# A change to a kernel

A Trainium2 kernel in Tile. Each change is traced through the code before it is run; then its result is given, and at the end why.

## The inputs

From the reference program:

~~~python
D_MODEL = 1024
BATCH = 1
SEQ = 2048
DEPTH = 1
CHUNK = 64
D_MLSTM = D_MODEL // 2
D_POOL = D_MODEL - D_MLSTM
N_HEADS = 4
HEAD_DIM = D_MLSTM // N_HEADS
CONV_WIDTH = 4
POOL_WINDOWS = (2, 4, 8, 16)
N_POOL_GROUPS = len(POOL_WINDOWS)
POOL_GROUP_DIM = D_POOL // N_POOL_GROUPS
N_EXPERT_GROUPS = 4
EXPERTS_PER_GROUP = 8
N_EXPERTS = N_EXPERT_GROUPS * EXPERTS_PER_GROUP
TOP_K = 2
D_EXPERT = D_MODEL // 2
MOE_BLOCK = 128
EPS = 1e-6
COL_U = 0
COL_V = COL_U + D_MLSTM
COL_O = COL_V + D_MLSTM
COL_I = COL_O + D_MLSTM
COL_F = COL_I + N_HEADS
COL_P = COL_F + N_HEADS
IN_COLS = COL_P + D_POOL
kernel_name = "hybrid_mlstm_pool_hmoe_block"
_drawn_inputs = setup_inputs
def setup_inputs(seed: int = 0) -> dict:
    key = jax.random.key(seed)
    ks = jax.random.split(key, 28)
    L = DEPTH
    def nrm(k, shape, scale):
        return jax.random.normal(k, shape, jnp.float32) * scale
    return {
        'x': nrm(ks[0], (BATCH, SEQ, D_MODEL), 1.0),
        'c': nrm(ks[1], (BATCH, D_MODEL), 1.0),
        'ada_w': nrm(ks[2], (L, D_MODEL, 6 * D_MODEL), D_MODEL ** -0.5),
        'ada_b': nrm(ks[3], (L, 6 * D_MODEL), 0.02),
        'norm1_g': 1.0 + nrm(ks[4], (L, D_MODEL), 0.02),
        'w_in': nrm(ks[5], (L, D_MODEL, IN_COLS), D_MODEL ** -0.5),
        'conv_w': nrm(ks[6], (L, CONV_WIDTH, D_MLSTM), CONV_WIDTH ** -0.5),
        'conv_b': nrm(ks[7], (L, D_MLSTM), 0.02),
        'w_q': nrm(ks[8], (L, N_HEADS, HEAD_DIM, HEAD_DIM), HEAD_DIM ** -0.5),
        'w_k': nrm(ks[9], (L, N_HEADS, HEAD_DIM, HEAD_DIM), HEAD_DIM ** -0.5),
        'b_igate': nrm(ks[10], (L, N_HEADS), 0.1),
        'b_fgate': jnp.linspace(3.0, 6.0, N_HEADS, dtype=jnp.float32)[None, :] + nrm(ks[11], (L, N_HEADS), 0.1),
        'mlstm_norm_g': 1.0 + nrm(ks[12], (L, D_MLSTM), 0.02),
        'mlstm_skip': 1.0 + nrm(ks[13], (L, D_MLSTM), 0.1),
        'w_pool': nrm(ks[14], (L, N_POOL_GROUPS, POOL_GROUP_DIM, POOL_GROUP_DIM), POOL_GROUP_DIM ** -0.5),
        'b_pool': nrm(ks[15], (L, D_POOL), 0.02),
        'pool_scale': 1.0 + nrm(ks[16], (L, D_POOL), 0.1),
        'w_out': nrm(ks[17], (L, D_MODEL, D_MODEL), D_MODEL ** -0.5),
        'norm2_g': 1.0 + nrm(ks[18], (L, D_MODEL), 0.02),
        'w_router_group': nrm(ks[19], (L, D_MODEL, N_EXPERT_GROUPS), D_MODEL ** -0.5),
        'b_router_group': nrm(ks[20], (L, N_EXPERT_GROUPS), 0.01),
        'w_router_expert': nrm(ks[21], (L, D_MODEL, N_EXPERTS), D_MODEL ** -0.5),
        'b_router_expert': nrm(ks[22], (L, N_EXPERTS), 0.01),
        'w_expert_gate': nrm(ks[23], (L, N_EXPERTS, D_MODEL, D_EXPERT), D_MODEL ** -0.5),
        'w_expert_up': nrm(ks[24], (L, N_EXPERTS, D_MODEL, D_EXPERT), D_MODEL ** -0.5),
        'w_expert_down': nrm(ks[25], (L, N_EXPERTS, D_EXPERT, D_MODEL), D_EXPERT ** -0.5),
        'final_g': 1.0 + nrm(ks[26], (D_MODEL,), 0.02),
    }
def setup_inputs(seed=0):
    import zlib
    import numpy as np
    out = dict(_drawn_inputs(seed))
    spreads = {}
    factors = {'b_igate': 200.0,
     'mlstm_norm_g': 3.791,
     'b_pool': 3.513,
     'b_router_group': 14.089,
     'b_router_expert': 15.047,
     'final_g': 21.64,
     'norm2_g': 2.682}
    for name, (base, spread) in spreads.items():
        noise = np.random.default_rng([zlib.crc32(name.encode()), seed]).standard_normal(out[name].shape)
        drawn = base * np.exp(spread * noise) if base else spread * noise
        out[name] = jnp.asarray(drawn.astype(out[name].dtype))
    for name, factor in factors.items():
        out[name] = (out[name] * factor).astype(out[name].dtype)
    return out
~~~

## The kernel

This version passes the check below. Parts that the changes do not touch are left out, as marked.

~~~python
from contextlib import ExitStack
import concourse.bass as bass
import concourse.tile as tile
from concourse import mybir
from concourse.bass import ds
from concourse._compat import with_exitstack
F32 = mybir.dt.float32
F32R = mybir.dt.float32r
BF16 = mybir.dt.bfloat16
I32 = mybir.dt.int32
AF = mybir.ActivationFunctionType
OP = mybir.AluOpType
AX = mybir.AxisListType
PSUM = bass.MemoryType.PSUM
DRAM = bass.MemoryType.DRAM
P = 128
T = 2048
D = 1024
DM = 512
NH = 4
DH = 128
EPS = 1e-6
NE = 32
NGR = 4
EPG = 8
DE = 512
KT = D // P
CH = 512
NT = CH // P
NC = T // CH
CAP = T
FAR = 1.0e38
COL_U, COL_V, COL_O, COL_I, COL_P = 0, 512, 1024, 1536, 1544
WINDOWS = (2, 4, 8, 16)
# ... lines 35 to 41 stand in the diff
    return bass.AP(tensor=ap.tensor, offset=ap.offset, ap=[[0, parts], [1, n]])
@with_exitstack
def body(ctx, tc, x, c, ada_w, ada_b, norm1_g, w_in, conv_w, conv_b, w_q, w_k, b_igate, b_fgate,
         mlstm_norm_g, mlstm_skip, w_pool, b_pool, pool_scale, w_out, norm2_g, w_rg, b_rg, w_re, b_re,
         w_eg, w_eu, w_ed, final_g, out):
    nc = tc.nc
    V, S, G, PE, SP = nc.vector, nc.scalar, nc.gpsimd, nc.tensor, nc.sync
    x2 = x.rearrange("b s d -> (b s) d")
    o2 = out.rearrange("b s d -> (b s) d")
    dram = ctx.enter_context(tc.tile_pool(name="dram", bufs=1, space=DRAM))
    acc = dram.tile([T, D], F32, name="acc")
    h2d = dram.tile([T, D], F32, name="h2d")
    table = dram.tile([NE * CAP, 2], F32, name="table")
    const = ctx.enter_context(tc.tile_pool(name="const", bufs=1))
    ident = const.tile([P, P], F32, name="ident")
    V.memset(ident, 1.0)
    G.affine_select(ident, ident, pattern=[[-1, P]], compare_op=OP.is_equal, fill=0.0, base=0, channel_multiplier=1)
# ... lines 59 to 62 left out
    G.iota(base_e, pattern=[[CAP, NE]], base=0, channel_multiplier=0, allow_small_or_imprecise_dtypes=True)
# ... lines 64 to 72 left out
    rank_at = [0] * NE
    for at, n, first_rank, step in ((slice(0, 2), 2, NE - 1, -1), (slice(2, NE, 2), NE // 2 - 1, NE // 2 - 1, 1),
                                    (slice(NE - 1, NE), 1, 0, 1), (slice(3, NE - 1, 4), NE // 4 - 1, 1, 1),
                                    (slice(5, NE, 4), NE // 4 - 1, NE // 2 - 2, -1)):
        rank_at[at] = [first_rank + step * i for i in range(n)]
        for b in range(NB):
            G.iota(place[:, b, at], pattern=[[step, n]], base=first_rank, channel_multiplier=0,
                   allow_small_or_imprecise_dtypes=True)
    def full_at(q):
# ... lines 82 to 89 stand in the diff
        tok = slots[:, b, 0, cols]
        pin(V.tensor_scalar(gix[b][:, cols], tok, float(T - 1), None, op0=OP.min))
        pin(V.tensor_copy(six[b][:, cols], tok))
    hx = ctx.enter_context(tc.tile_pool(name="hx", bufs=1))
    sel = const.tile([P, 2, NE], F32, name="sel")
# ... lines 95 to 99 left out
    cnt_p = const.tile([1, NE], I32, name="cnt_p")
# ... lines 101 to 105 left out
    def rsqrt(pool, v, shape, name, pin=lambda i: i):
# ... lines 107 to 109 left out
        for _ in range(3):
            pin(V.scalar_tensor_tensor(t, v, -0.5, y, op0=OP.mult, op1=OP.mult))
            pin(V.tensor_tensor(t, t, y, op=OP.mult))
            pin(V.scalar_tensor_tensor(y, t, 1.5, y, op0=OP.add, op1=OP.mult))
        return y
    def split(hi, lo, src, lo_eng=None):
        i = S.activation(hi, src, AF.Copy)
        j = (lo_eng or V).tensor_tensor(lo, src, hi.bitcast(F32), op=OP.subtract)
# ... lines 118 to 124 stand in the diff
            return self.pools[self.of_tag.get(tag, 2)].tile(shape, dtype, name=name, tag=tag, bufs=bufs)
    class Banks:
        pool = None
        def tile(self, shape, dtype, name, tag=None, bufs=1):
            return self.pool.tile(shape, dtype, name=name, tag=tag or name, bufs=bufs) if self.pool else big(shape)
    wb, ps = Tiles(), Banks()
# ... lines 131 to 133 left out
    raws, units, xgs, loads, gathers, scats = {}, {}, {}, [], [], []
    def load(e):
        if e >= NE:
            return
        q = nc.values_load((ids if e > 1 else first_ids)[0:1, e:e + 1], engines=(mybir.EngineType.SP,), min_val=0,
                           max_val=NE - 1)
        eg, eu = (a[ds(q, 1)].rearrange("a p j n -> (a p) j n") for a in (egw, euw))
        ed = edw[ds(q, 1)].rearrange("a p s n -> (a p) s n")
        for m, src in enumerate((eg, eu)):
            for h in range(2):
                raw = hx.tile([P, 4, 512], F32, name="eraw", tag="h", bufs=4)
                loads.append(SP.dma_start(raw, src[:, h * 4:h * 4 + 4, :]))
                raws[e, m, 2 * h], raws[e, m, 2 * h + 1] = raw[:, 0:2, :], raw[:, 2:4, :]
                yield
        for q in range(4):
            raw = hx.tile([P, 1, D], F32, name="eraw", tag="whi" if q < 2 else "wlo", bufs=2)
# ... lines 150 to 156 stand in the diff
        if e >= NE:
# ... lines 158 to 170 stand in the diff
        if e >= NE:
            return
        xg = xgs[e, 1] if b == 2 else hx.tile([P, D], F32, name="xg", tag=f"wraw{b}") if e or b else \
            wb.tile([P, D], F32, name="xg", tag="elo03")
        r = T if e or b else T - CH
        at = bass.IndirectOffsetOnAxis(ap=at_of(gix, gix_0, e, b)[0:n], axis=0)
        gathers.append(keep(G.indirect_dma_start(out=xg[0:n], out_offset=None, in_=h2d[0:r, :], bounds_check=r - 1,
                                                 oob_is_err=False, in_offset=at)))
        xgs[e, b] = xg
    def gather_further(e):
        if e < NE and full_at(e):
            gather(e, 1)
        elif e < NE and half_at(e):
            gather(e, 1, SR)
    def x_t(e, b):
        xg = xgs[e, b]
        n = "" if b == 0 else "i"
        xh = wb.tile([P, KT, P], F32R, name="xh" + n, bufs=1)
        xl = wb.tile([P, KT, P], F32R, name="xl" + n, bufs=1)
        for q in range(2):
            p_ = ps.tile([P, 4, P], F32, name="pxt", tag="pxt", bufs=2)
            for j in range(4):
                PE.transpose(p_[:, j, :], xg[:, q * 4 + j::KT], ident)
            s = slice(q * 4, q * 4 + 4)
            keep(S.activation(xh[:, s, :], p_, AF.Copy))
            keep(V.tensor_tensor(xl[:, s, :], p_, xh[:, s, :].bitcast(F32), op=OP.subtract))
        return xh, xl
    def mm3(out_, ah, al, bh, bl, first, last):
# ... lines 199 to 226 stand in the diff
        def turn(self, h):
            p_ = ps.tile([P, 2, P], F32, name="pat", bufs=1)
            for j in range(2):
                PE.transpose(p_[:, j, :], self.a[:, (2 * h + j) * P:(2 * h + j + 1) * P], ident)
            s = slice(2 * h, 2 * h + 2)
            keep(S.activation(self.ah[:, s, :], p_, AF.Copy))
            keep(V.tensor_tensor(self.al[:, s, :], p_, self.ah[:, s, :].bitcast(F32), op=OP.subtract))
        def down(self, k, hf):
            if hf not in self.py:
                self.py[hf] = ps.tile([P, 512], F32, name=f"py{hf}", bufs=1)
            hi, lo = units[self.e, 2, k]
            cs = slice(hf * 512, hf * 512 + 512)
# ... lines 239 to 245 stand in the diff
        def add(self):
            at = bass.IndirectOffsetOnAxis(ap=at_of(six, six_0, self.e, self.b), axis=0)
            with ExitStack() as order:
                if not (self.e or self.b):
                    order.enter_context(tc.issue_after(scats[-1].ins))
                keep(G.indirect_dma_start(out=acc[:, :], in_=self.y, in_offset=None, bounds_check=T - 1,
                                          oob_is_err=False, out_offset=at, compute_op=OP.add))
    class Half:
        def __init__(self, e, b, at, within):
            self.e, self.b, self.at, self.within = e, b, at, within
            self.xs = wb.tile([P, KT, P], F32R, name="xs", tag="xhi", bufs=1)
            self.y = wb.tile([SR, D], F32, name="ys", tag="xli", bufs=1)
            self.a = self.y[:, 512:1024]
            self.pus, self.py, self.as_ = {}, {}, None
        def turn_x(self, i):
            p_ = ps.tile([P, 4, SR], F32, name="pxs", tag="pxt", bufs=2)
            for j in range(4):
                PE.transpose(p_[:, j, :], xgs[self.e, self.b][0:SR, i * 4 + j::KT], ident[0:SR, 0:SR])
            s = slice(i * 4, i * 4 + 4)
            keep(S.activation(self.xs[:, s, 0:SR], p_, AF.Copy))
            keep(V.tensor_tensor(self.xs[:, s, SR:P], p_, self.xs[:, s, 0:SR].bitcast(F32), op=OP.subtract))
        def mm2(self, out_, a, bh, bl, first, last):
            PE.matmul(out_, a, bh, start=first, stop=False)
            PE.matmul(out_, a, bl, start=False, stop=last)
        def added(self, out_, p_):
            keep(S.activation(out_, p_[SR:P, :], AF.Copy))
            keep(V.tensor_tensor(out_, p_[0:SR, :], out_, op=OP.add))
        def gate(self):
            self.pg = ps.tile([P, DE], F32, name="pgs", tag="py0", bufs=1)
            for k in range(KT):
                hi, lo = units[self.e, 0, k // 2]
                self.mm2(self.pg, self.xs[:, k, :], hi[:, k % 2, :], lo[:, k % 2, :], k == 0, k == KT - 1)
        def silu(self):
            for h in range(2):
                cs = slice(h * 256, h * 256 + 256)
                self.added(self.a[:, cs], self.pg[:, cs])
            for h in range(2):
                cs = slice(h * 256, h * 256 + 256)
                keep(S.activation(self.a[:, cs], self.a[:, cs], AF.Silu))
        def up(self, h, k0=0, k1=KT):
            if k0 == 0:
                self.pus[h] = ps.tile([P, 256], F32, name="pu", bufs=2)
            cs = slice(h * 256, h * 256 + 256)
            for k in range(k0, k1):
                hi, lo = units[self.e, 1, k // 2]
                self.mm2(self.pus[h], self.xs[:, k, :], hi[:, k % 2, cs], lo[:, k % 2, cs], k == 0, k == KT - 1)
        def gated(self, h):
            cs = slice(h * 256, h * 256 + 256)
            t_ = self.y[:, cs]
            self.added(t_, self.pus[h])
            keep(V.tensor_tensor(self.a[:, cs], self.a[:, cs], t_, op=OP.mult))
        def turn(self, h):
            if self.as_ is None:
                self.as_ = wb.tile([P, 4, P], F32R, name="ahl", tag="ah", bufs=1) if self.within else \
                    hx.tile([P, 4, P], F32R, name="ahl", tag="wraw1")
            p_ = ps.tile([P, 2, SR], F32, name="pas", tag="pat", bufs=1)
            for j in range(2):
                PE.transpose(p_[:, j, :], self.a[:, (2 * h + j) * P:(2 * h + j + 1) * P], ident[0:SR, 0:SR])
            s = slice(2 * h, 2 * h + 2)
            keep(S.activation(self.as_[:, s, 0:SR], p_, AF.Copy))
            keep(V.tensor_tensor(self.as_[:, s, SR:P], p_, self.as_[:, s, 0:SR].bitcast(F32), op=OP.subtract))
        def down(self, k, hf):
            if hf not in self.py:
                self.py[hf] = ps.tile([P, 512], F32, name="pys", tag=f"py{hf}", bufs=1)
            hi, lo = units[self.e, 2, k]
            cs = slice(hf * 512, hf * 512 + 512)
            self.mm2(self.py[hf], self.as_[:, k, :], hi[:, 0, cs], lo[:, 0, cs], k == 0, k == 3)
        def weigh(self, hf):
            cs = slice(hf * 512, hf * 512 + 512)
            self.added(self.y[:, cs], self.py[hf])
            keep(V.scalar_tensor_tensor(self.y[:, cs], self.y[:, cs], gts[self.b][0:SR, self.e:self.e + 1],
                                        gate_f[0:SR, cs], op0=OP.mult, op1=OP.mult))
        def add(self):
            keep(G.indirect_dma_start(out=acc[:, :], in_=self.y, in_offset=None, bounds_check=T - 1, oob_is_err=False,
                                      out_offset=bass.IndirectOffsetOnAxis(ap=self.at[0:SR, self.e:self.e + 1], axis=0),
                                      compute_op=OP.add))
# ... lines 322 to 327 stand in the diff
        A.gated(0)
        after("up0")
        A.up(1, 0, KT // 2)
        A.turn(0)
        A.up(1, KT // 2, KT)
        A.gated(1)
        after("up1")
        for hf in range(2):
            A.down(0, hf)
        A.turn(1)
        after("turn")
        for hf in range(2):
            A.down(1, hf)
        after("down")
        for k in (2, 3):
            for hf in range(2):
                A.down(k, hf)
        for hf in range(2):
            A.weigh(hf)
        if e < NE - 1:
            A.add()
        return A.y
    def half_core(e, b, after=lambda m: None):
        H = Half(e, b, six[b], True)
        for i in range(2):
            H.turn_x(i)
        H.gate()
        after("silu")
        H.silu()
        H.up(0)
        H.gated(0)
        after("up0")
        H.up(1, 0, KT // 2)
        H.turn(0)
        H.up(1, KT // 2, KT)
        H.gated(1)
        after("up1")
        H.down(0, 0)
        H.down(1, 0)
        H.turn(1)
        H.down(0, 1)
        H.down(1, 1)
        after("turn")
        for hf in range(2):
            for k in (2, 3):
                H.down(k, hf)
            H.weigh(hf)
        after("down")
        if e < NE - 1:
            H.add()
# ... lines 378 to 384 stand in the diff
        after("gate")
        A.gate(KT // 2, KT)
        A.silu()
        H.gate()
        after("silu")
        A.up(0)
        A.gated(0)
        H.silu()
        A.up(1, 0, KT // 2)
        A.turn(0)
        A.up(1, KT // 2, KT)
        A.gated(1)
        after("up0")
        H.up(0, 0, KT // 2)
# ... lines 399 to 407 stand in the diff
        A.weigh(0)
        after("turn")
        for k in range(2):
            A.down(k, 1)
        H.turn(1)
        for k in (2, 3):
            A.down(k, 1)
        A.weigh(1)
        A.add()
        after("down")
        for hf in range(2):
            for k in range(4):
                H.down(k, hf)
            H.weigh(hf)
        H.add()
    lst = const.tile([1, 2 * NE + 1], I32, name="llist")
    def late_blocks(lp):
        nb = lp.tile([1, NE], F32, name="lnb")
        inc = lp.tile([1, NE], F32, name="linc")
        one = lp.tile([1, NE], F32, name="lone")
        jj = lp.tile([1, NE], F32, name="ljj")
# ... lines 429 to 435 stand in the diff
                if half_at(q) == half_at(r[0]) and full_at(q) == full_at(r[0]) and (len(r) == 1 or q - r[-1] == r[1] - r[0]):
                    r.append(q)
                    break
            else:
                runs.append([q])
# ... lines 441 to 445 left out
        for b in range(1, CAP // P):
            for r, at in runs if b < NB else [(None, slice(0, NE))]:
                if r and b == 1 and full_at(r[0]):
                    continue
                least = P + SR if r and b == 1 and half_at(r[0]) else b * P
                keep(V.scalar_tensor_tensor(nb[:, at], cnts[0:1, at], float(least), nb[:, at], op0=OP.is_gt, op1=OP.add))
                yield
        keep(V.tensor_tensor_scan(inc, one, nb, 0.0, op0=OP.mult, op1=OP.add))
        yield
        end, before = slice(NE - 1, NE), slice(NE - 2, NE - 1)
        keep(V.tensor_scalar(ej[:, 0:1], inc[:, end], 0.0, None, op0=OP.is_gt))
        yield
        for b in range(NB):
            keep(V.scalar_tensor_tensor(nb[:, end], cnts[0:1, end], float(b * P), nb[:, end], op0=OP.is_gt, op1=OP.add))
            yield
        keep(V.scalar_tensor_tensor(inc[:, end], nb[:, end], ej[:, 0:1], inc[:, before], op0=OP.mult, op1=OP.add))
        yield
        keep(V.tensor_scalar(jj, base_e[0:1, :], 1.0 / CAP, None, op0=OP.mult))
# ... lines 464 to 466 left out
        keep(V.tensor_reduce(ej, le, axis=AX.X, op=OP.add))
# ... lines 468 to 477 left out
        keep(V.tensor_tensor(nb, nb, one, op=OP.add))
# ... lines 479 to 488 left out
        keep(V.tensor_reduce(jj, le, axis=AX.X, op=OP.add))
        yield
        keep(V.tensor_tensor(bj, bj, jj, op=OP.subtract))
# ... lines 492 to 499 left out
    lt = actx_l.enter_context(tc.tile_pool(name="lt", bufs=2, side="right"))
    small = actx_l.enter_context(tc.tile_pool(name="small", bufs=2, side="right"))
    psa = actx_l.enter_context(tc.tile_pool(name="ps", bufs=4, space=PSUM))
# ... lines 503 to 507 left out
    with ExitStack() as actx:
        wl = actx.enter_context(tc.tile_pool(name="wl", bufs=1, side="right"))
        actx_e = ctx.enter_context(ExitStack())
        wk = actx_e.enter_context(tc.tile_pool(name="wk", bufs=2))
        ca = actx_e.enter_context(tc.tile_pool(name="ca", bufs=1))
        def x1_tile(name, t):
            return (lt if t % NT > 1 else wl).tile([P, D], F32, name=name, tag="x1", bufs=2)
# ... lines 515 to 624 left out
        raw_q, unit_q, again = [], [], []
# ... lines 626 to 640 left out
        def prepare():
            raw, left = raw_q.pop(0)
            if -8 <= left < -4:
                hi = wb.tile(list(raw.shape), F32R, name="whi", tag=f"ehi1{left + 8}")
                lo = wb.tile(list(raw.shape), F32R, name="wlo", tag=f"elo1{left + 8}")
            else:
                hi = hx.tile(list(raw.shape), F32R, name="whi", tag="whi", bufs=2)
                lo = hx.tile(list(raw.shape), F32R, name="wlo", tag="wlo", bufs=2)
# ... lines 649 to 677 left out
        def in_v(ch, vh, ifc):
            w = 264 if vh == 0 else 256
            pb = [big([P, w]) for _ in range(NT)]
            for kh in range(2):
                hi, lo = next_unit()
# ... lines 683 to 693 left out
        def in_w(evac):
            pb = [big([P, CH]) for _ in range(2)]
            for kh in range(2):
                hi, lo = next_unit()
# ... lines 698 to 714 left out
        def out_w(ch, hf, tiles, ss, need_y, kept):
            cs = slice(hf * 512, hf * 512 + 512)
# ... lines 717 to 719 left out
            for n, kk in enumerate((2, 3, 0, 1)):
                if n == 2:
                    need_y()
                hi, lo = kept.pop(0) if kept else next_unit()
# ... lines 724 to 741 left out
            for t in tiles:
# ... lines 743 to 747 left out
                    x1s[ch, t] = x1_tile("x1", t)
                x1 = x1s[ch, t]
# ... lines 750 to 770 left out
            def parts(j, hf):
                hh, hl = hhs[j // HK][:, j % HK, :], hls[j // HK][:, j % HK, :]
                if ch:
                    V.tensor_copy(hh, hf)
                    V.tensor_tensor(hl, hf, hh.bitcast(F32), op=OP.subtract)
                else:
                    b = B1[:, j:j + 1]
                    first(V.tensor_scalar(hh, hf, b, None, op0=OP.add))
                    first(V.scalar_tensor_tensor(hl, hf, b, hh.bitcast(F32), op0=OP.add, op1=OP.subtract))
# ... lines 780 to 1165 left out
        def first_place():
            vals = small.tile([P, 1, NE], F32, name="fvals", tag="cand", bufs=1)
            t_ = small.tile([P, NE], F32, name="fpick", tag="pick", bufs=1)
            e0 = small.tile([P, 2], F32, name="e0", bufs=1)
# ... lines 1170 to 1234 left out
        def rank():
            t_ = lt.tile([NE, 4 + NB, NE], F32, name="key", tag="t2k", bufs=2)
# ... lines 1237 to 1301 left out
        for _ in range(KT):
            next(a1)
        for _ in range(3):
            next(b1)
        for _ in a1:
            pass
        for _ in range(KT):
            next(h0)
        for _ in range(KT - 3):
# ... lines 1311 to 1317 left out
        for _ in b1:
            pass
        for _ in range(HK):
            next(h0)
        ahead(2)
        for _ in h0:
# ... lines 1324 to 1326 left out
        for w in (w_q, w_k):
            t_ = lt.tile([P, NH, DH], F32, name="wqk", tag="t2k", bufs=2)
# ... lines 1329 to 1332 left out
        for w in wqk:
# ... lines 1334 to 1336 left out
            t_ = wk.tile([P, NH, P], F32, name="wqkt", tag="t2k2", bufs=2)
# ... lines 1338 to 1354 left out
        first(V.tensor_tensor(bps, bp, pscl, op=OP.mult))
# ... lines 1356 to 1365 left out
        G.affine_select(pen, pen, pattern=[[1, P]], compare_op=OP.is_ge, fill=1.0e30, base=0, channel_multiplier=-1)
        upper = lt.tile([P, P], BF16, name="upper", bufs=1)
        V.memset(upper, 1.0)
        G.affine_select(upper, upper, pattern=[[1, P]], compare_op=OP.is_gt, fill=0.0, base=0, channel_multiplier=-1)
# ... lines 1370 to 1374 left out
        G.iota(i128, pattern=[[1, P]], base=0, channel_multiplier=0, allow_small_or_imprecise_dtypes=True)
        i32m = i128[:, 0:NE]
        iott = lt.tile([P, T // P], F32, name="iott", bufs=1)
        G.iota(iott, pattern=[[P, T // P]], base=0, channel_multiplier=1, allow_small_or_imprecise_dtypes=True)
# ... lines 1379 to 1390 left out
        for ch in range(NC):
# ... lines 1392 to 1435 left out
            def need_y():
# ... lines 1437 to 1442 left out
                if ch == NC - 1:
                    actx_e.close()
                    wb.pools[0] = mctx.enter_context(tc.tile_pool(name="w0", reuse_waits="tile", bufs=1))
# ... lines 1446 to 1457 left out
            if ch == NC - 1:
                for _ in first_load:
                    pass
                for m in range(2):
                    split_w(0, m)
                for _ in range(4):
                    next(second_load)
# ... lines 1465 to 1468 left out
        gather(0, 1)
        with tc.issue_after(gathers[-1].ins):
            for _ in last_scatter[0]:
                pass
        fetch_slots()
    with mctx:
        wb.pools[1] = mctx.enter_context(tc.tile_pool(name="w1", reuse_waits="tile", bufs=1))
        x0 = x_t(0, 0)
        split_w(0, 2)
        for _ in second_load:
            pass
        with tc.issue_after(last_logits[0].ins):
            core(0, 0, x0)
        actx_l.close()
        cm = wb.pools[2] = mctx.enter_context(tc.tile_pool(name="cm", reuse_waits="tile", bufs=1, side="right"))
        ps.pool = mctx.enter_context(tc.tile_pool(name="psm", reuse_waits="tile", bufs=2, space=PSUM))
        late = late_blocks(cm)
        dyn = slice(1, NE)
        def turn_slots():
            tb = of_order["tb"]
            tp = ps.tile([P, 2, NB * NE], F32, name="ptb", tag="pat", bufs=1)
# ... lines 1490 to 1493 left out
            tp = of_order["tp"].rearrange("p v (b e) -> p b v e", b=NB)
            keep(V.tensor_copy(slots[:, :, :, dyn], tp[:, :, :, dyn]))
            indices(0, dyn, keep)
        six_h = cm.tile([P, NE], I32, name="six_h")
# ... lines 1498 to 1504 stand in the diff
        def fetch_rows(t_):
            r = len(rows_) * P
            SP.dma_start(t_, acc[r:r + P, :])
            rows_.append(t_)
        def squares(xs, name="ssf"):
            ss = cm.tile([P, len(xs)], F32, name=name, bufs=2)
            for i, x_ in enumerate(xs):
                jf = hx.tile([P, D], BF16, name="jf", tag="wraw0")
# ... lines 1513 to 1527 left out
        def norm_rows(*tiles, eng=V):
            for j in tiles:
                scaled(rows_[j], roots_of[j // 4 * 4], j % 4, eng)
                SP.dma_start(o2[j * P:(j + 1) * P, :], rows_[j])
# ... lines 1532 to 1539 stand in the diff
            keep(G.indirect_dma_start(out=x_, out_offset=None, in_=acc[:, :], bounds_check=T - 1, oob_is_err=False,
                                      in_offset=bass.IndirectOffsetOnAxis(ap=gix[b][:, q:q + 1], axis=0)))
        def add_again(b):
            keep(V.tensor_tensor(again[b], again[b], last_y[b], op=OP.add))
        def store_again(b):
            q = NE - 1
            return keep(G.indirect_dma_start(out=o2, out_offset=bass.IndirectOffsetOnAxis(ap=six[b][:, q:q + 1], axis=0),
# ... lines 1547 to 1559 stand in the diff
                        fetch_rows(hx.tile([P, D], F32, name="xf", tag=tag, bufs=2))
                for i in range(2):
                    room_again(i)
                    fetch_again(i)
            elif (b, m) == (0, "down"):
                norm_squares(0)
            elif (b, m) == (0, "end"):
                norm_roots(0)
                norm_rows(0, 1, 2, 3)
                norm_squares(4)
            elif (b, m) == (1, "silu"):
                norm_squares(8)
            elif (b, m) == (1, "up0"):
                norm_roots(4)
                norm_rows(5, eng=G)
                norm_rows(4)
            elif (b, m) == (1, "up1"):
                norm_rows(6)
                norm_rows(7, eng=G)
            elif (b, m) == (1, "turn"):
                add_again(0)
                norm_squares(12)
            elif (b, m) == (1, "down"):
# ... lines 1583 to 1619 stand in the diff
                    gather(1, 0)
                elif e == 0 and m == "up0":
                    place_further()
                if e == NE - 4 and m == "silu":
                    for _ in late:
# ... lines 1625 to 1690 stand in the diff
        fetch_again(2)
        lds, (cnt,) = nc.values_load_multi_w_load_instructions(cnt_p[0:1, NE - 1:NE], min_val=0, max_val=CAP,
                                                               bass_reorder=False)
        for i in lds:
            if i.ins.engine != mybir.EngineType.SP:
                keep(i)
        firsts = []
        def rest(m):
            if m == "silu":
                again[3] = squares([again[i] for i in range(2)], "ssa")
                norm_roots(12)
                norm_rows(8, 10)
                norm_rows(13, 15, eng=G)
            elif m == "up0":
                again[3] = roots(again[3], 2, "rsa")
            elif m == "up1":
                norm_rows(12)
            elif m == "turn":
                norm_rows(14)
                for i in range(2):
                    scaled(again[i], again[3], i, (V, G)[i])
            elif m == "down":
                stored = [store_again(b) for b in range(2)]
                tc.declare_no_dep(stored[1].ins, stored[0].ins, reason="an expert has a token once")
                firsts.extend(stored)
        with tc.If(cnt > 2 * P) as much:
            with tc.If(cnt > 2 * P + SR) as more:
                y = core(NE - 1, 2, x_t(NE - 1, 2), rest)
                keep(V.tensor_tensor(again[2], again[2], y, op=OP.add))
            with more.Else():
                y = half_core(NE - 1, 2, rest)
                keep(V.tensor_tensor(again[2][0:SR], again[2][0:SR], y, op=OP.add))
            scaled(again[2], roots(squares([again[2]], "ssc"), 1, "rsc"), 0)
            stored = store_again(2)
            for i in firsts:
                tc.declare_no_dep(stored.ins, i.ins, reason="an expert has a token once")
# ... lines 1727 to 1729 left out
        for _ in late:
            pass
    n_late = nc.values_load(lst[0:1, 2 * NE:2 * NE + 1], min_val=0, max_val=NE)
    with tc.If(n_late > 0):
        with ExitStack() as lctx:
            lb = lctx.enter_context(tc.tile_pool(name="lb", bufs=1))
            lw = lctx.enter_context(tc.tile_pool(name="lw", bufs=2))
            ps = lctx.enter_context(tc.tile_pool(name="psl", bufs=1, space=PSUM))
# ... lines 1738 to 1743 left out
            with tc.For_i(0, n_late, 1) as j:
                qv = nc.values_load(lst[0:1, ds(j, 1)], engines=(mybir.EngineType.SP,), min_val=0, max_val=NE - 1)
                ev = nc.values_load(ids[0:1, ds(qv, 1)], engines=(mybir.EngineType.SP,), min_val=0, max_val=NE - 1)
                bv = nc.values_load(lst[0:1, ds(j + NE, 1)], engines=(mybir.EngineType.SP,), min_val=0,
                                    max_val=CAP // P - 1)
# ... lines 1749 to 1759 left out
                xh = lb.tile([P, KT, P], F32R, name="lxh")
                xl = lb.tile([P, KT, P], F32R, name="lxl")
# ... lines 1762 to 1768 left out
                def part(src, k, n):
                    raw = lw.tile([P, 1, 512], F32, name="lraw")
                    SP.dma_start(raw, src[ds(ev, 1), :, k * 512:(k + 1) * 512].rearrange("a p n -> p a n"))
                    hi = lw.tile([P, 512], F32R, name="lhi")
                    lo = lw.tile([P, 512], F32R, name="llo")
# ... lines 1774 to 1776 left out
                for m, src in enumerate((wgr, wur)):
                    for k in range(KT):
                        hi, lo = part(src, k, 512)
# ... lines 1780 to 1788 left out
                ah = lb.tile([P, 4, P], F32R, name="lah")
                al = lb.tile([P, 4, P], F32R, name="lal")
# ... lines 1791 to 1793 left out
                for hf in range(2):
                    cs = slice(hf * 512, hf * 512 + 512)
                    py = ps.tile([P, 512], F32, name="lpy")
                    for k in range(4):
                        hi, lo = part(wdr, 2 * k + hf, 512)
# ... lines 1799 to 1805 left out
        with ExitStack() as fctx:
            fp = fctx.enter_context(tc.tile_pool(name="fp", reuse_waits="tile", bufs=3))
# ... lines 1808 to 1811 left out
                xt_ = fp.tile([P, n, D], F32, name="xf", bufs=4)
# ... lines 1813 to 1827 left out
def kernel(**inputs):
# ... lines 1829 to 1835 left out
    for name in _INS:
        a = _np.ascontiguousarray(inputs[name])
        arrays[f"in_{name}_dram"] = a
        args.append(nc.dram_tensor(f"in_{name}_dram", a.shape, _mybir.dt.from_np(a.dtype), kind="ExternalInput").ap())
    for i, (shape, dtype) in enumerate(_OUTS):
        dt = _mybir.dt.from_np(_np.dtype(dtype))
        args.append(nc.dram_tensor(f"out_{i}_dram", shape, dt, kind="ExternalOutput").ap())
# ... lines 1843 to 1846 left out
~~~

## The check

Each version is built for the chip and then run in the instruction-level simulator with its race detector on. The run must end, and the outputs must be finite and agree with the reference within bounds. A version can fail by a data race, a semaphore race, a deadlock, NaN or inf, wrong values, a read of memory that it has not written, or a refusal by the build. The simulator fills memory that was never written with NaN and refuses most reads of bytes that still belong to an earlier tile. Tile gives a tile its slot at its first write; tiles of one tag take their slots in the order in which the code first writes them, while other ready work may be reordered; a deadlock over slots is found when the kernel is built.

## Change 1, to the kernel above

~~~diff
--- before.py
+++ after.py
@@ -35,7 +35,7 @@
 HALO = 15
 NB = 3
 SR = P // 2
-N_FULL, N_HALF, OPEN_HALF, OPEN_NONE = 4, 9, 6, 16
+N_FULL, N_HALF = 4, 9
 def bc(ap, shape):
     return ap.to_broadcast(shape)
 def row_ap(ap, n, parts=P):
@@ -82,8 +82,6 @@
         return q == 0 or rank_at[q] < N_FULL
     def half_at(q):
         return N_FULL <= rank_at[q] < N_FULL + N_HALF
-    def open_at(q):
-        return q != NE - 1 and (rank_at[q] < OPEN_HALF or N_FULL + N_HALF <= rank_at[q] < OPEN_NONE or q == 0)
     ecol = const.tile([P, 1], F32, name="ecol")
     G.iota(ecol, pattern=[[0, 1]], base=0, channel_multiplier=1, allow_small_or_imprecise_dtypes=True)
     def indices(b, cols, pin=lambda i: i):
@@ -118,7 +116,7 @@
         return i, j
     class Tiles:
         pools = {}
-        of_tag = {f"{a}{b}": 0 for a in ("ehi", "elo") for b in ("00_0", "01_0", "02", "03", "10", "11", "12", "13")}
+        of_tag = {f"{a}{m}{q}": 0 for a in ("ehi", "elo") for m in range(2) for q in range(4)}
         of_tag.update({t: 1 for t in ("xh", "xl", "act", "ah", "al", *(f"{a}2{q}" for a in ("ehi", "elo") for q in range(4)))})
         def tile(self, shape, dtype, name, tag=None, bufs=1):
             tag = tag or name
@@ -150,7 +148,7 @@
             loads.append(SP.dma_start(raw, ed[:, q:q + 1, :]))
             raws[e, 2, q] = raw
             yield
-    on_pool = {False: ((1, 1), (2, 1), (2, 3)), True: ((0, 1), (0, 3), (1, 1), (1, 3), (2, 1), (2, 3))}
+    on_pool = ((0, 1), (0, 3), (1, 1), (1, 3), (2, 1), (2, 3))
     def keep(i):
         return tc.keep_in_program_order(i) if ps.pool else i
     def split_w(e, m, qs=range(4)):
@@ -158,13 +156,21 @@
             return
         n, w = (2, 512) if m < 2 else (1, 1024)
         for q in qs:
-            n_ = f"{m}{q}_{e % 2}" if m == 0 and q < 2 else f"{m}{q}"
-            hi = wb.tile([P, n, w], F32R, name="ehi", tag="ehi" + n_)
-            lo = wb.tile([P, n, w], F32R, name="elo", tag="elo" + n_)
-            i, j = split(hi, lo, raws[e, m, q], G if (m, q) in on_pool[e == 0] else V)
+            hi = wb.tile([P, n, w], F32R, name="ehi", tag=f"ehi{m}{q}")
+            lo = wb.tile([P, n, w], F32R, name="elo", tag=f"elo{m}{q}")
+            i, j = split(hi, lo, raws[e, m, q], G if e == 0 and (m, q) in on_pool else V)
             keep(i)
             keep(j)
             units[e, m, q] = hi, lo
+    def coming(e0):
+        further = (part for e in range(e0 + 1, NE) for part in load(e))
+        for e in range(e0, NE):
+            for m in range(3):
+                for q in range(4):
+                    split_w(e, m, (q,))
+                    if m == 2 or q % 2:
+                        next(further, None)
+                    yield
     def at_of(tiles, tile_0, e, b):
         return tiles[b][:, e:e + 1] if e or b else tile_0
     def gather(e, b, n=P):
@@ -199,28 +205,36 @@
         PE.matmul(out_, ah, bh, start=first, stop=False)
         PE.matmul(out_, ah, bl, start=False, stop=False)
         PE.matmul(out_, al, bh, start=False, stop=last)
+    def mm_all(out_, xh, xl, parts, k0, k1):
+        for k in range(k0, k1):
+            hi = parts(k)[0]
+            PE.matmul(out_, xh[:, k, :], hi, start=k == 0, stop=False)
+            PE.matmul(out_, xl[:, k, :], hi, start=False, stop=False)
+        for k in range(k0, k1):
+            PE.matmul(out_, xh[:, k, :], parts(k)[1], start=False, stop=k == KT - 1)
     class Block:
-        def __init__(self, e, b, x):
-            self.e, self.b, (self.xh, self.xl) = e, b, x
-            self.pg = ps.tile([P, DE], F32, name="pg", bufs=1)
-            self.a = wb.tile([P, DE], F32, name="act", bufs=1)
-            self.ah = wb.tile([P, 4, P], F32R, name="ah", bufs=1)
-            self.al = wb.tile([P, 4, P], F32R, name="al", bufs=1)
+        def __init__(self, e, b, x, beside=False):
+            self.e, self.b, self.x = e, b, x
+            self.n = "i" if beside else ""
+            self.pg = None
+            self.a = wb.tile([P, DE], F32, name="act", tag="act" + self.n)
+            self.ah = wb.tile([P, 4, P], F32R, name="ah", tag="ah" + self.n)
+            self.al = wb.tile([P, 4, P], F32R, name="al", tag="al" + self.n)
             self.pus, self.py, self.y = {}, {}, None
+        def turn_x(self, i):
+            if i == 0:
+                self.x = x_t(self.e, self.b)
         def gate(self, k0=0, k1=KT):
-            for k in range(k0, k1):
-                hi, lo = units[self.e, 0, k // 2]
-                mm3(self.pg, self.xh[:, k, :], self.xl[:, k, :], hi[:, k % 2, :], lo[:, k % 2, :], k == 0, k == KT - 1)
+            if k0 == 0:
+                self.pg = ps.tile([P, DE], F32, name="pg", tag="py0" if self.n else "pg", bufs=1)
+            mm_all(self.pg, *self.x, lambda k: [t_[:, k % 2, :] for t_ in units[self.e, 0, k // 2]], k0, k1)
         def silu(self):
             keep(S.activation(self.a, self.pg, AF.Silu))
         def up(self, h, k0=0, k1=KT):
             if k0 == 0:
                 self.pus[h] = ps.tile([P, 256], F32, name="pu", bufs=2)
             cs = slice(h * 256, h * 256 + 256)
-            for k in range(k0, k1):
-                hi, lo = units[self.e, 1, k // 2]
-                mm3(self.pus[h], self.xh[:, k, :], self.xl[:, k, :], hi[:, k % 2, cs], lo[:, k % 2, cs], k == 0,
-                    k == KT - 1)
+            mm_all(self.pus[h], *self.x, lambda k: [t_[:, k % 2, cs] for t_ in units[self.e, 1, k // 2]], k0, k1)
         def gated(self, h):
             cs = slice(h * 256, h * 256 + 256)
             keep(V.tensor_tensor(self.a[:, cs], self.a[:, cs], self.pus[h], op=OP.mult))
@@ -239,7 +253,7 @@
             mm3(self.py[hf], self.ah[:, k, :], self.al[:, k, :], hi[:, 0, cs], lo[:, 0, cs], k == 0, k == 3)
         def weigh(self, hf):
             if self.y is None:
-                self.y = wb.tile([P, D], F32, name="y", tag="y" if self.e or self.b else "xh")
+                self.y = wb.tile([P, D], F32, name="y", tag="y" + self.n if self.e or self.b else "xh")
             cs = slice(hf * 512, hf * 512 + 512)
             keep(V.scalar_tensor_tensor(self.y[:, cs], self.py[hf], at_of(gts, slot_0[:, 1:2], self.e, self.b),
                                         gate_f[:, cs], op0=OP.mult, op1=OP.mult))
@@ -322,6 +336,7 @@
     def core(e, b, x, after=lambda m: None):
         A = Block(e, b, x)
         A.gate()
+        after("gate")
         A.silu()
         after("silu")
         A.up(0)
@@ -378,7 +393,7 @@
         return H.y
     def joint_core(e, x, after):
         A = Block(e, 0, x)
-        H = Half(e, 1, six_h, False)
+        H = Block(e, 1, None, True) if full_at(e) else Half(e, 1, six_h, False)
         A.gate(0, KT // 2)
         for i in range(2):
             H.turn_x(i)
@@ -399,9 +414,10 @@
         A.turn(1)
         H.up(0, KT // 2, KT)
         H.gated(0)
+        after("up1")
         H.up(1)
         H.gated(1)
-        after("up1")
+        after("up")
         for k in range(4):
             A.down(k, 0)
         H.turn(0)
@@ -429,7 +445,7 @@
         le = lp.tile([1, NE, NE], F32, name="lle")
         ej = lp.tile([1, NE], F32, name="lej")
         keep = tc.keep_in_program_order
-        shut = [q for q in range(NE - 1) if not open_at(q)]
+        shut = list(range(NE - 1))
         runs = []
         for q in shut:
             for r in runs:
@@ -1498,7 +1514,7 @@
         def place_further():
             for b in range(1, NB):
                 indices(b, dyn, keep)
-            lim = wb.tile([P, NE], F32, name="lim", tag="ehi01_1")
+            lim = wb.tile([P, NE], F32, name="lim")
             keep(V.tensor_scalar(lim[:, dyn], cnts[:, dyn], float(P + SR), 2.0 * T, op0=OP.is_gt, op1=OP.mult))
             keep(V.tensor_tensor(six_h[:, dyn], lim[:, dyn], slots[:, 1, 0, dyn], op=OP.add))
         fg, rows_ = [], []
@@ -1532,8 +1548,7 @@
         sums_of, roots_of = {}, {}
         again, last_y = {}, []
         def room_again(b):
-            tag, n = (("xh", 1), ("xl", 1), ("ehi00_0", 1))[b]
-            again[b] = wb.tile([P, D], F32, name="xa", tag=tag, bufs=n)
+            again[b] = wb.tile([P, D], F32, name="xa", tag=("xh", "xl", "xa")[b])
         def fetch_again(b):
             q = NE - 1
             x_ = again[b]
@@ -1547,13 +1562,12 @@
                                              in_=again[b], in_offset=None, bounds_check=T - 1, oob_is_err=False))
         def last_hook(b, m):
             if (b, m) == (0, "silu"):
-                for q in range(2):
-                    for part in ("ehi", "elo"):
-                        fetch_rows(wb.tile([P, D], F32, name="xf", tag=f"{part}0{q}_0"))
                 for _ in range(4):
                     t_ = hx.tile([P, 2, D], F32, name="xf", tag="h", bufs=4)
                     for i in range(2):
                         fetch_rows(t_[:, i, :])
+                for tag in ("yi", "xf0", "xf1", "xf2"):
+                    fetch_rows(wb.tile([P, D], F32, name="xf", tag=tag))
             elif (b, m) == (0, "up1"):
                 for tag in ("whi", "wlo"):
                     for _ in range(2):
@@ -1583,37 +1597,34 @@
                 norm_roots(8)
                 norm_rows(9, 11, eng=G)
         x1 = [x_t(0, 1)]
-        gather(0, 2)
+        feed = coming(1)
+        def take(n):
+            for _ in range(n):
+                next(feed, None)
         for e in range(NE):
-            if e:
-                split_w(e, 0, (2, 3))
-                if not open_at(e):
-                    gather_further(e + 1)
-                if not half_at(e):
-                    split_w(e, 1, (1, 0, 2, 3))
-            for _ in load(e + 1) if e else ():
-                pass
             nxt = []
-            def own(m, e=e):
+            last = e == NE - 1
+            def between(m, e=e, nxt=nxt, last=last):
                 if m == "gate":
-                    split_w(e, 1, (1, 0, 2, 3))
+                    take(2 if e else 0)
+                elif last:
+                    pass
                 elif m == "silu":
-                    split_w(e, 2, (0, 1))
+                    take(2)
                 elif m == "up0":
-                    split_w(e, 2, (3, 2) if half_at(e) else (2,))
-                elif m == "up1" and not half_at(e):
-                    split_w(e, 2, (3,))
-            def following(m, e=e, nxt=nxt):
-                if m == "up1":
-                    split_w(e + 1, 0, (0,))
+                    take(2 if e and (full_at(e) or half_at(e)) else 1)
+                elif m == "up1" and not (e and (full_at(e) or half_at(e))):
+                    take(2)
+                elif m == "up":
+                    take(1)
                 elif m == "turn":
-                    if e + 1 < NE:
-                        nxt.append(x_t(e + 1, 0))
+                    take(1)
+                    nxt.append(x_t(e + 1, 0))
                     gather(e + 2, 0)
                     for _ in range(2 if e else 0):
                         next(late, None)
                 elif m == "down":
-                    split_w(e + 1, 0, (1,))
+                    take(2)
                 if e == 0 and m == "silu":
                     turn_slots()
                     place_slots()
@@ -1625,66 +1636,28 @@
                         pass
                     fg.append(cm.tile([P, D], F32, name="fg", tag="lle"))
                     SP.dma_start(fg[0], row_ap(final_g, D))
-                if e == NE - 1:
-                    last_hook(1, m)
-            def both(m, own=own, following=following):
-                own(m)
-                following(m)
+            if e:
+                take(2)
+                gather_further(e + 1)
             if e == 0:
-                core(0, 1, x1[0], following)
-            elif full_at(e):
+                core(0, 1, x1[0], between)
+                gather_further(1)
+            elif last:
                 x1 = []
-                def first_then(m, own=own, e=e, x1=x1):
-                    own(m)
+                def first_then(m, e=e, x1=x1, between=between):
+                    between(m)
                     if m == "turn":
                         x1.append(x_t(e, 1))
-                    if m == "down":
+                    elif m == "down":
                         gather(e, 2)
-                    if e == NE - 1:
-                        last_hook(0, m)
+                    last_hook(0, m)
                 last_y[:] = [core(e, 0, x0, first_then)]
-                if e == NE - 1:
-                    last_hook(0, "end")
-                last_y.append(core(e, 1, x1[0], following))
-            elif half_at(e):
-                joint_core(e, x0, both)
+                last_hook(0, "end")
+                last_y.append(core(e, 1, x1[0], lambda m: last_hook(1, m)))
+            elif full_at(e) or half_at(e):
+                joint_core(e, x0, between)
             else:
-                core(e, 0, x0, both)
-            if open_at(e):
-                with ExitStack() as after_loads:
-                    after_loads.enter_context(tc.issue_after(loads[-1].ins))
-                    lds, (cnt,) = nc.values_load_multi_w_load_instructions(
-                        cnt_p[0:1, e:e + 1], min_val=0, max_val=CAP, bass_reorder=False)
-                for i in lds:
-                    if i.ins.engine != mybir.EngineType.SP:
-                        keep(i)
-                def third(e=e):
-                    if not full_at(e):
-                        gather(e, 2)
-                    with tc.If(cnt > 2 * P + SR) as more:
-                        core(e, 2, x_t(e, 2))
-                    with more.Else():
-                        half_core(e, 2)
-                def second_and_third(e=e):
-                    core(e, 1, x_t(e, 1))
-                    with tc.If(cnt > 2 * P):
-                        third()
-                if full_at(e):
-                    with tc.If(cnt > 2 * P):
-                        third()
-                elif half_at(e):
-                    with tc.If(cnt > P + SR):
-                        gather(e, 1)
-                        second_and_third()
-                else:
-                    with tc.If(cnt > P):
-                        gather(e, 1)
-                        with tc.If(cnt > P + SR) as more:
-                            second_and_third()
-                        with more.Else():
-                            half_core(e, 1)
-            if open_at(e):
-                gather_further(e + 1)
+                core(e, 0, x0, between)
             x0 = nxt[0] if nxt else None
         add_again(1)
         room_again(2)
~~~

### Trace

1. The hunks, in order.
   - Constants: `OPEN_HALF`, `OPEN_NONE` and `open_at` go.
   - `of_tag`: 16 first-stage tags `ehi{m}{q}`, `elo{m}{q}` on pool 0; the `_0`/`_1` pairs go.
   - `on_pool` becomes a tuple, used only for e == 0; `split_w` loses the parity suffix.
   - `coming`: a generator that interleaves splits with `load(e+1)`.
   - `mm_all`: hi products first, then lo products.
   - `Block`: `beside`, new tags `acti`, `ahi`, `ali`, `yi`, and `pg` in bank tag `py0`.
   - `core` and `joint_core`: extra hooks; H may be a Block.
   - `late_blocks`: `shut` is every q below 31.
   - `lim`, `xa`, `xf0` to `xf2`: new tags.
   - Main loop: `take`, `between`, no runtime Ifs for third blocks.

2. Does `coming` overwrite a raw tile before its split? `load` yields eight times: four `h` tiles of two units each, then two `whi` and two `wlo`. `next(further, None)` runs when `m == 2 or q % 2`: after (0,1), (0,3), (1,1), (1,3), then all four of m = 2, which is eight. At (1,0,1) the first part of load(2) takes the `h` slot whose two units were just split. At (1,2,0) it takes the first `whi` slot, just read. The pairing is the same for e = 30, and at e = 31 the generator is empty and yields None. Slots rotate in the right order.

3. Are units written before use, and not overwritten early? During e = 0: silu 2, up0 1, up1 2, turn 1, down 2, total 8. At e = 1, `if e: take(2)` makes 10 and "gate" makes 12. A single block then takes 2+1+2+1+2 = 8 of the next expert. A joint one takes silu 2, up0 2, up 1, turn 1, down 2, also 8. At e = 31 the opening take gives 10 and "gate" gives 12; other hooks pass.
   Gate reads m = 0, up reads m = 1: present at 10. The last two m = 2 units arrive before any `down`.

4. Is a slot's next writer behind its last reader? In `joint_core`, "silu" follows `H.gate()`, so m = 0 is free. "up" follows `H.up(1)`, so m = 1 is free. In `core`, "up1" takes (0,3) and (1,0) after `A.up(1, KT // 2, KT)`. The m = 2 tags are rewritten only at the next expert's opening take, after all downs. No cycle over slots appears.

5. Can the beside Block collide in PSUM? Tags are `pg` 1, `pu` 2, `py0` 1, `py1` 1, `pat` 1, `pxt` 2: eight banks. `H.gate()` takes `py0`; `H.silu()` reads it before `A.down(k, 0)` first writes the next `py0`. `H.down` follows `A.weigh(0)`. Each tile opens its bank after the earlier one is read.

6. Is `mm_all` a correct group? The first matmul has `start=k == 0`. The later half starts at k = 4 with start False, and the only stop is on lo of k = 7. No second group shares the bank, so no bit is cleared in between. All three products hi·hi, lo·hi, hi·lo are there, so the sum is unchanged but for order.

7. Could `gather_further(e + 1)`, now before the core, destroy xg of e? Both use `wraw1`. Ranks: slice(3,31,4) gives 1 to 7, slice(5,32,4) gives 14 down to 8, and 31 has rank 0. Full are 0, 31, 3, 7, 11; half are 15, 19, 23, 27 and 13, 17, 21, 25, 29. All but 0 are odd, so no two neighbours share the tag; expert 1 is neither. `gather(31, 2)` reuses `xgs[31, 1]` after `x_t(31, 1)` at "turn". These reads are ordered.

8. Do removed third blocks lose tokens? `shut` now has full experts; `if r and b == 1 and full_at(r[0]): continue` skips their done block, and b = 2 counts them at 256. Halves use 192, and `lim` drops their second block whole when over. Lines 441 to 445 and 464 to 499, which build the block numbers, are left out. The printed thresholds agree.

9. Is `ids` ready for `load(2)` at e = 0, "silu", ahead of `turn_slots`? Its writer is in omitted lines; nothing printed decides against it.

10. Last expert: `last_y[0]` and `last_y[1]` share tag `y`. `add_again(0)` at (1,"turn") precedes the second block's first `weigh`. `xh` and `xl` are reused at (0,"up1") after `A.up(1)`. Rows 8 to 11 go to `yi`, `xf0` to `xf2`, in index order. Values hold.

11. Does the space hold? Per partition, all live together inside `mctx`:
   - `hx`: `h` 4 × 8192 = 32768; `whi` and `wlo` 4 × 4224 = 16896; `wraw0`, `wraw1` 8448. Total 58112. `wraw2` is not counted, since b == 2 takes `xgs[e, 1]`.
   - `w0`: 16 × 4096 = 65536.
   - `w1`: `xh`, `xl` 8192; `act`, `ah`, `al` 6144; eight m = 2 tags 32768. Total 47104.
   - `cm`: `xhi`, `xli` 8192; `y`, `yi` 8192; `acti`, `ahi`, `ali` 6144; `xa` 4096; `xf0` to `xf2` 12288; `lle` 4096. Total 43008.
   The sum is 213760 bytes, which is already over 208 KiB, before `ident` 512, `sel` 256, `lim` 128, `six_h` 128, `lst` 260, the late vectors, `slots`, and the 4096-byte-wide `gate_f`.

12. Is that over the limit? The Trainium skill's SBUF page gives 224 KiB active and about 208 KiB usable after 16 KiB of DMA-descriptor scratch; this kernel issues indirect DMAs from GpSimd, which use that scratch. The passing version had `cm` at `xhi`, `xli`, `y`, `lle` and four split tiles, 16384 + 16384 = 32768, so 203520 before constants. Roughly 8 KiB of constants fits there. The change adds 10240 net, leaving nothing for constants. A smaller scratch could be set in `kernel()`, whose lines are left out, so this stays a strong suspicion rather than a proof.

13. Weighing. Order, slots, banks and counts close. The only failing place is the space sum: the printed tiles alone pass 208 KiB. It would be met at build, ahead of any run. The forecast is a refusal for lack of SBUF space, with real doubt over the builder's exact limit.

Verdict before the run: the build refuses it (chance of passing: 46 in 100).

### Result

The version was refused by the build.

~~~text
ValueError: Not enough space for pool "cm" with 43.3125 kb per partition, max_allocated=0 in MemoryType.SB. There was 33.28125 kb per partition left
  Pool allocated at kernel.py:1499
  line 1817, in kernel: body(tc, *args)
~~~

## Trying a fix

Steps 11 and 12 found this: `cm` asks for 43.3125 kb where 33.28125 kb remains, 10.03125 kb short. The tags `xf0`, `xf1` and `xf2` account for 12 kb. Their three rows need room already paid for: the `h` slots after rows 0 to 3 are stored.

~~~diff
--- before.py
+++ after.py
@@ -1567,6 +1567,5 @@
                     for i in range(2):
                         fetch_rows(t_[:, i, :])
-                for tag in ("yi", "xf0", "xf1", "xf2"):
-                    fetch_rows(wb.tile([P, D], F32, name="xf", tag=tag))
+                fetch_rows(wb.tile([P, D], F32, name="xf", tag="yi"))
             elif (b, m) == (0, "up1"):
                 for tag in ("whi", "wlo"):
@@ -1582,4 +1581,8 @@
                 norm_rows(0, 1, 2, 3)
                 norm_squares(4)
+                for n in (2, 1):
+                    t_ = hx.tile([P, 2, D], F32, name="xf", tag="h", bufs=4)
+                    for i in range(n):
+                        fetch_rows(t_[:, i, :])
             elif (b, m) == (1, "silu"):
                 norm_squares(8)
~~~

`cm` falls to 31.3125 kb, under the 33.28125 kb left. Rows 9 to 12 now take `whi` and `wlo`, and rows 13 to 15 take two `h` slots at (0, "end"), before `norm_squares(12)` at (1, "turn"). Their fetches wait only for the earlier stores of rows 0 to 3, so no cycle appears. The left-out lines, above all the writer of `ids` and the late lists, may still hide a second fault; passing is likelier than not. Chance of passing: 74 in 100.

The patched version passed the check.

The run confirms that `cm` now fits and that the row fetches build and pass; the patched version was not run on a chip. The patch cures the fault for the check. It moves some fetches later: rows 9 to 11 go from (0, "silu") to (0, "up1"), and rows 13 to 15 go from (0, "up1") to (0, "end"), into slots that rows 0 to 3 have left. "wait only for the earlier stores" is too narrow: the fetches also follow the adds into `acc`.

## Why change 1 failed

What decides the case is the tags that get a slot of their own: a tag missing from `of_tag` goes to pool 2 through `self.of_tag.get(tag, 2)`, and each one not shared is paid for on its own. Before the change, rows 0 to 3 and the third `xa` tile borrowed pool 0's `_0` split tags, and `lim` borrowed a `_1` tag. The printed lines leave the other pools as large as they were. The 44352 bytes asked, less a growth of 10368, make 33984, so `cm` then had 96 of its 34080 bytes to spare.

On a chip. The build refuses this version, so no program exists and nothing reaches a chip.

The trace in hindsight. The forecast was right, and for the real cause. Steps 11 and 12 decided it: the printed tiles sum to 213760 bytes, and the 43008 counted for `cm` lacks only 1344 bytes of small tiles.

Step 12 is false in "The change adds 10240 net": `lim` loses its shared tag, so the growth is 10368. Step 4 is false in "rewritten only at the next expert's opening take": the "gate" hook also takes two, (2,2) and (2,3), still after all downs of the expert before. Step 8 overstates what is missing: of lines 464 to 499, lines 467, 478 and 489 to 491 are printed, though they do not give the block numbers alone.

The 4096 bytes of `gate_f` in step 11, the scratch size in step 12, the list building in step 8 and `ids` in step 9 rested on left-out lines. The message settles the space. The patched version leaves the code behind steps 8 and 9 as the change wrote it, and it passed.

To carry over. When a change adds or renames tags, or drops shared ones, recount each pool that the tag table sends them to, the default pool included, and set the net growth against the bytes left, counting small tiles that used to borrow a slot.
